# A change to a kernel

A Trainium2 kernel in raw Bass. Each change is traced through the code before it is run; then its result is given, and at the end why.

## The inputs

From the reference program:

~~~python
D_MODEL = 1024
BATCH = 1
SEQ = 1024
DEPTH = 1
DEC_BATCH = 8
DEC_SEQ = 16
PAST_LEN = 512
CHUNK = 64
RET_HEADS = 4
RET_DK = 128
RET_DV = 128
ROPE_BASE = 10000.0
ATT_HEADS = 4
ATT_HEAD_DIM = 128
IDX_HEADS = 8
IDX_DIM = 64
TOPK_MAX = 256
Q_BLOCK = 128
NUM_BUCKETS = 32
MAX_DISTANCE = 128
N_GROUPS = 4
EXPERTS_PER_GROUP = 8
N_EXPERTS = N_GROUPS * EXPERTS_PER_GROUP
TOP_E = 2
D_EXPERT = 256
ROW_BLOCK = 128
EPS = 1e-6
NEG_INF = -1e30
RET_WIDTH = RET_HEADS * RET_DV
ATT_WIDTH = ATT_HEADS * ATT_HEAD_DIM
MIX_WIDTH = RET_WIDTH + ATT_WIDTH
PROJ_SIZES = (RET_HEADS * RET_DK, RET_HEADS * RET_DK, RET_WIDTH, RET_WIDTH, ATT_WIDTH, ATT_WIDTH, ATT_WIDTH, IDX_HEADS * IDX_DIM, IDX_DIM, IDX_HEADS)
N_PROJ = 2 * RET_HEADS * RET_DK + 2 * RET_WIDTH + 3 * ATT_WIDTH + IDX_HEADS * IDX_DIM + IDX_DIM + IDX_HEADS
kernel_name = 'hybrid_retention_dsa_hmoe_stream'
_drawn_inputs = setup_inputs
def setup_inputs(seed: int = 0) -> dict:
    key = jax.random.key(seed)
    ks = jax.random.split(key, 20)
    f32 = jnp.float32
    def nrm(k, shape, scale):
        return jax.random.normal(k, shape, f32) * scale
    return {
        'x_prompt': nrm(ks[0], (BATCH, SEQ, D_MODEL), 1.0),
        'x_sample': nrm(ks[1], (DEC_BATCH, DEC_SEQ, D_MODEL), 1.0),
        'cache_attn_k': nrm(ks[2], (DEPTH, DEC_BATCH, PAST_LEN, ATT_HEADS, ATT_HEAD_DIM), 1.0),
        'cache_attn_v': nrm(ks[3], (DEPTH, DEC_BATCH, PAST_LEN, ATT_HEADS, ATT_HEAD_DIM), 1.0),
        'cache_idx_k': nrm(ks[4], (DEPTH, DEC_BATCH, PAST_LEN, IDX_DIM), 1.0),
        'state_ret': nrm(ks[5], (DEPTH, DEC_BATCH, RET_HEADS, RET_DK, RET_DV), 1.0),
        'rel_bias': nrm(ks[6], (NUM_BUCKETS, ATT_HEADS), 0.1),
        'g_mix': 1.0 + nrm(ks[7], (DEPTH, D_MODEL), 0.01),
        'w_in': nrm(ks[8], (DEPTH, D_MODEL, N_PROJ), D_MODEL ** -0.5),
        'g_ret': 1.0 + nrm(ks[9], (DEPTH, RET_WIDTH), 0.01),
        'w_out': nrm(ks[10], (DEPTH, MIX_WIDTH, D_MODEL), MIX_WIDTH ** -0.5),
        'g_ffn': 1.0 + nrm(ks[11], (DEPTH, D_MODEL), 0.01),
        'w_group': nrm(ks[12], (DEPTH, D_MODEL, N_GROUPS), D_MODEL ** -0.5),
        'b_group': nrm(ks[13], (DEPTH, N_GROUPS), 0.01),
        'w_expert_router': nrm(ks[14], (DEPTH, D_MODEL, N_GROUPS, EXPERTS_PER_GROUP), D_MODEL ** -0.5),
        'b_expert_router': nrm(ks[15], (DEPTH, N_GROUPS, EXPERTS_PER_GROUP), 0.01),
        'w_gate': nrm(ks[16], (DEPTH, N_EXPERTS, D_MODEL, D_EXPERT), D_MODEL ** -0.5),
        'w_up': nrm(ks[17], (DEPTH, N_EXPERTS, D_MODEL, D_EXPERT), D_MODEL ** -0.5),
        'w_down': nrm(ks[18], (DEPTH, N_EXPERTS, D_EXPERT, D_MODEL), D_EXPERT ** -0.5),
        'g_final': 1.0 + nrm(ks[19], (D_MODEL,), 0.01),
    }
def setup_inputs(seed=0):
    import zlib
    import numpy as np
    out = dict(_drawn_inputs(seed))
    spreads = {}
    factors = {'rel_bias': 4.443,
     'b_group': 5.485,
     'b_expert_router': 11.05,
     'g_final': 181.986,
     'g_ret': 4.652,
     'g_ffn': 2.695}
    for name, (base, spread) in spreads.items():
        noise = np.random.default_rng([zlib.crc32(name.encode()), seed]).standard_normal(out[name].shape)
        drawn = base * np.exp(spread * noise) if base else spread * noise
        out[name] = __import__('jax').numpy.asarray(drawn.astype(out[name].dtype))
    for name, factor in factors.items():
        out[name] = (out[name] * factor).astype(out[name].dtype)
    return out
~~~

## The kernel

This version passes the check below. Parts that the changes do not touch are left out, as marked.

~~~python
import math
from contextlib import ExitStack
import numpy as np
import concourse.bass as bass
from concourse import mybir
F32 = mybir.dt.float32
I32 = mybir.dt.int32
F32R = mybir.dt.float32r
ALU = mybir.AluOpType
ACT = mybir.ActivationFunctionType
AX = mybir.AxisListType.X
P = 128
D = 1024
KD = D // P
SEQ, NB, NS, PAST = 1024, 8, 16, 512
TP = SEQ // P
T = TP + 1
NTOK = T * P
RH = AH = 4
# ... lines 20 to 23 left out
NE = NG * EPG
DE = 256
CAP, ROWS = 96, 32
PARTS_OF = P // ROWS
NMAIN = NE * CAP // P
NOVER = 24
NBLK = NMAIN + NOVER
NSLOT = 5
NO_ROW = 4096
EPS = 1e-6
# ... lines 34 to 39 left out
WORDS = 53200
HEAD_W = 2 * P + 6
# ... lines 42 to 48 stand in the diff
    return TOPK_P if j < NSC - 1 else TOPK_S
def decays():
    return (1.0 - np.exp2(-5.0 - np.arange(RH))).astype(np.float64)
def slot_position(row):
    part, nth = row // ROWS, row % ROWS
# ... lines 54 to 56 left out
def last_block(e):
    return (CAP * (e + 1) - 1) // P
def const_table():
# ... lines 60 to 78 left out
    at, n = {}, 0
    for k, a in parts.items():
        at[k] = (n, n + a.shape[1])
# ... lines 82 to 94 left out
    half = P // 2
# ... lines 96 to 110 left out
LATE = CAT["before"][0]
# ... lines 112 to 114 left out
def build(nc, i_, o_):
    ctx = ExitStack()
    with ctx:
# ... lines 118 to 120 left out
        def bank(n, start=0, width=512):
            return psum[:, 512 * n + start:512 * n + start + width]
        def sem(name):
            return ctx.enter_context(nc.semaphore(name))
        top, places = [0], []
        def place(at, words, pattern=None, dtype=F32, **kw):
            places.append(at)
            a = nc.alloc_sbuf_tensor_at(f"place{len(places)}", [P, words], dtype, offset=arena_at + 4 * at, align_bytes=4)[:, :]
            return a.rearrange(pattern, **kw) if pattern else a
        def take(words, pattern=None, **kw):
            top[0] += words
            return place(top[0] - words, words, pattern, **kw)
# ... lines 133 to 138 left out
        def C(name):
            start, end = CAT[name]
            return cst[:, start:end] if start < LATE else cst_late[:, start - LATE:end - LATE]
# ... lines 142 to 147 left out
        bit, shift, one = (take(1).bitcast(I32) for _ in range(3))
        neg_i, stays = take(NSC).bitcast(I32), take(NSC).bitcast(I32)
        nabove, minus = take(NSC), take(len(BY_ACT))
        half = take(1)
        mark_h = top[0] = -(-top[0] // 8) * 8
# ... lines 153 to 155 left out
        mark = top[0]
        hT_hi = take_rounded(KD * NTOK, "p (k n) -> p k n", k=KD)
        mark_hi = top[0]
        top[0] = mark_mix
# ... lines 160 to 162 left out
        relu = [take(D)]
# ... lines 164 to 172 left out
        top[0] = mark_hi
# ... lines 174 to 184 left out
        top[0] = mark_hi + 2 * KD * 512
# ... lines 186 to 199 left out
        top[0] = mark_mix + 4 * NTOK + KD * 512
        qkT = [take(2 * P) for _ in range(2)]
        assert top[0] <= mark
        top[0] = mark_hi
# ... lines 204 to 224 left out
        top[0] = mark_hi
# ... lines 226 to 251 left out
        top[0] = mark
# ... lines 253 to 255 left out
        top[0] = LATE + 8 - LATE % 8 + 2 * KD * DE
# ... lines 257 to 263 left out
        top[0] = mark_hi
        x1 = take(T * D, "p (t d) -> p t d", t=T)
        slots = take(2 * T, "p (j t) -> p j t", j=2).bitcast(I32)
        gates = take(2 * T, "p (j t) -> p j t", j=2)
        block_frames, block_rows = (take(NBLK).bitcast(I32) for _ in range(2))
        over_meta = take(NOVER + 1).bitcast(I32)
        mark_route = top[0]
# ... lines 271 to 282 left out
        picks = take((T + 1) * NE, "p (t n) -> p t n", t=T + 1)
# ... lines 284 to 287 left out
        top_logit, first, rank, slot, beyond, row_value = (take(2 * T, "p (j t) -> p j t", j=2) for _ in range(6))
# ... lines 289 to 291 left out
        slots_f, slot_row, slot_block = (take(2 * T, "p (j t) -> p j t", j=2) for _ in range(3))
# ... lines 293 to 298 left out
        up_at = [LATE + 8 - LATE % 8] + [mark_h + 2 * KD * DE * n for n in range(3)] + [mark]
        dn_at = [mark + 2 * KD * DE, mark + 2 * KD * DE + 2 * D] + [mark_h + 6 * KD * DE + 2 * D * n for n in range(3)]
# ... lines 301 to 304 left out
        assert all(at + 2 * KD * DE <= AT_ROWS or at >= mark for at in up_at)
        w_gu, w_dn = [up(at) for at in up_at], [dn(at) for at in dn_at]
        top[0] = mark_route
        x_rows = [take(D) for _ in range(2)]
        xT = [take(D, "p (k n) -> p k n", k=KD) for _ in range(2)]
        silu6, hid = ([take(DE) for _ in range(2)] for _ in range(2))
        hidT = [take(DE, "p (k n) -> p k n", k=2) for _ in range(2)]
        y_rows = [take(D) for _ in range(2)]
        frames_now, rows_now = (take(1).bitcast(I32) for _ in range(2))
        over_at = up_at[3]
# ... lines 315 to 328 stand in the diff
        consts_in = sem("consts_in")
        x_landed, x_three_in = [sem(f"x_landed{n}") for n in range(3)], sem("x_three_in")
        w_idx_in, small_in, key_both = sem("w_idx_in"), sem("small_in"), sem("key_both")
        ssq_done, ms_done, rstd_done, h_done, tr_done, w_idx_hi = (sem(n) for n in ("ssq_done", "ms_done", "rstd_done", "h_done", "tr_done", "w_idx_hi"))
        proj1_done, proj1_read = sem("proj1_done"), sem("proj1_read")
        pool_set, route_scaled = sem("pool_set"), sem("route_scaled")
        w_idx_low, bias_vec_done, bias_out, bias_in = sem("w_idx_low"), sem("bias_vec_done"), sem("bias_out"), sem("bias_in")
        consts_late_in, both_cross, iq_zero_done = sem("consts_late_in"), sem("both_cross"), sem("iq_zero_done")
        idx_out = sem("idx_out")
        idx_done, relu_done, acc_done = sem("idx_done"), sem("relu_done"), sem("acc_done")
        dve = sem("dve")
        low_done, hi_done, lo_done = sem("low_done"), sem("hi_done"), sem("lo_done")
        pair_in = [sem(f"pair_in{n}") for n in range(2)]
# ... lines 342 to 349 left out
        s_old_in, s_new_out, state_out, s_new_done = sem("s_old_in"), sem("s_new_out"), sem("state_out"), sem("s_new_done")
# ... lines 351 to 356 left out
        bias_dram = nc.dram_tensor("bias_vectors", (AH, P, 3 * P), F32).ap()
# ... lines 358 to 361 left out
        LATE_PASS = len(passes) - 2
        assert LATE_PASS % 4 == 2 and all(SCORES[passes[u][0]] <= 512 for u in range(LATE_PASS - 3, LATE_PASS + 2))
# ... lines 364 to 369 stand in the diff
        ORDER = [0, 1, 2, 3, TP, 4, 5, 6, 7]
        GROUPS = [2 if b == TP else (b + 4) // 4 for b in ORDER]
        SAMPLE = ORDER.index(TP)
        CACHED = [0, 2, 4, 6, 1, 3, 5, 7]
        OUT_ORDER = [0, 1, 2, 3, 5, SAMPLE, 6, 7, 8]
        def out_count(i):
            return OUT_ORDER.index(i) + 1
# ... lines 377 to 388 left out
        QUERIES = [r for r in RESULTS if r[0] == "query"]
# ... lines 390 to 421 left out
        PARTS, CHOSEN = ((0, 4), (4, TP), (TP, T)), (1, 3, 4)
# ... lines 423 to 445 left out
        exp_ready, exp_done, picks_done, rank_ps, slots_done = (sem(n) for n in ("exp_ready", "exp_done", "picks_done", "rank_ps", "slots_done"))
        rows_done = sem("rows_done")
        mix_hi_done, mix_lo_done, frames_ps, frames_done = (sem(n) for n in ("mix_hi_done", "mix_lo_done", "frames_ps", "frames_done"))
# ... lines 449 to 451 left out
        x6_in = [sem(f"x6_in{n}") for n in range(2)]
        y_out = [sem(f"y_out{n}") for n in range(2)]
        xT_first, gu_ps, hid_done, hid_ps, hidT_done, dn_ps, y_act, y_dve = (sem(n) for n in (
# ... lines 455 to 462 stand in the diff
            "g_final_in", "x2_done", "out_done"))
        y7_in = [sem(f"y7_in{n}") for n in range(T - RING)]
        y7_out = [sem(f"y7_out{n}") for n in range(3)]
# ... lines 466 to 468 left out
        (wo_ps, x1_done, h2_done, h2tr_ps, h2T_done, rt_ps, rt_done) = (sem(n) for n in (
            "wo_ps", "x1_done", "h2_done", "h2tr_ps", "h2T_done", "rt_ps", "rt_done"))
        counted, tables_set, frames_set = ((slots_done, n + 1) for n in range(3))
# ... lines 472 to 477 stand in the diff
            for t in range(3):
                sp.dma_start(x_in[t], x_tile(t)).then_inc(x_landed[t], 16)
            sp.dma_start(x_three[0], x_p[3 * P:6 * P, :].rearrange("(t p) d -> p t d", p=P)).then_inc(x_three_in, 16)
# ... lines 481 to 522 left out
            for h in range(RH):
                sp.wait_ge(w_lo_done, 4 * (h + 1))
                if h + 1 < RH:
# ... lines 526 to 531 stand in the diff
                sp.dma_start(o_["ret_s"][0, :, h].rearrange("b k v -> k b v"), s_old).then_inc(s_new_out, 16)
                sp.wait_ge(s_new_out, 16 * (h + 1))
                if h + 1 < RH:
                    sp.dma_start(s_old, i_["state_ret"][0, :, h + 1].rearrange("b k v -> k b v")).then_inc(s_old_in, 16)
                if h + 2 < RH:
# ... lines 537 to 609 left out
            def load_gate_up(e):
                if e >= NSLOT:
                    sp.wait_ge(gu_ps, last_block(e - NSLOT) + 1)
# ... lines 613 to 615 left out
            def load_down(e):
                if e >= NSLOT:
                    sp.wait_ge(dn_ps, last_block(e - NSLOT) + 1)
                elif not BEFORE_FRAMES[e]:
                    sp.wait_ge(frames_ps, len(PARTS))
                sp.dma_start(w_dn[e % NSLOT], i_["w_down"][0, e].rearrange("(p k) n -> p k n", k=2)).then_inc(dn_in[e % NSLOT], 16)
# ... lines 622 to 632 stand in the diff
            load_down(2)
            sp.wait_ge(*counted)
            n_over = sp.value_load(over_meta[0:1, NOVER:NOVER + 1], min_val=0, max_val=NOVER)
            with sp.If(0 < n_over):
                sp.wait_ge(*tables_set)
                with sp.Fori(0, NOVER) as i:
                    with sp.If(i < n_over):
                        e = sp.value_load(over_meta[0:1, bass.ds(i, 1)], min_val=0, max_val=NE - 1)
                        w_g, w_u, w_d = (i_[n][0, bass.ds(e, 1)] for n in ("w_gate", "w_up", "w_down"))
# ... lines 642 to 650 left out
            for e in range(NSLOT, NE):
                load_gate_up(e)
# ... lines 653 to 661 stand in the diff
            pool.memset(half, -0.5).then_inc(pool_set, 1)
            pool.memset(iq_zero, 0.0).then_inc(pool_set, 1)
            pool.wait_ge(pool_set, 2)
            def move_low(u):
# ... lines 666 to 669 left out
                pool.dma_start(iq_pair[64:128, tiles[0]:tiles[-1] + 1, 2 * c, :], low[0:64]).then_inc(pair_in[u % 2], 16)
                pool.dma_start(iq_pair[0:64, tiles[0]:tiles[-1] + 1, 2 * c + 1, :], low[64:128]).then_inc(pair_in[u % 2], 16)
            def inverse_root(t):
                pool.wait_ge(ms_done, t + 1)
# ... lines 674 to 682 left out
            pool.dma_start(ik_hi[64:128, :], ik_hi[0:64, :]).then_inc(key_both, 16)
            pool.dma_start(ik_lo[64:128, :], ik_lo[0:64, :]).then_inc(key_both, 16)
            pool.dma_start(ikT_s[64:128, :], ikT_s[0:64, :]).then_inc(key_both, 16)
            for u in range(8, 12):
                move_low(u)
            pool.wait_ge(search_done, 1)
# ... lines 689 to 695 stand in the diff
                if n < STEPS:
                    if n >= 2:
                        pool.wait_ge(qkT_ps, n - 1)
                    pool.wait_ge(proj_rot, n + 1)
                    pool.tensor_tensor(qk_rot[b], qk_c[b], qk_s[b], ALU.add).then_inc(rot_done, 1)
# ... lines 701 to 721 left out
            pool.tensor_tensor(stays, kth_bits, stays, ALU.add).then_inc(kth_add, 1)
            for t in range(T):
                pool.wait_ge(ms_done, T + t + 1)
                pool.tensor_tensor(rstd5[:, t:t + 1], ssq5[:, t:t + 1], half, ALU.pow).then_inc(rstd_done, 1)
            pool.wait_ge(frames_done, 1)
            pool.wait_ge(h2_out[0], 16 * ((T + 1) // 2))
            pool.wait_ge(h2_out[1], 16 * (T // 2))
            def gather(e):
                if e >= 2:
                    pool.wait_ge(h2tr_ps, T + e - 1)
                pool.indirect_dma_start(x_rows[e % 2], None, h2_dram, bass.IndirectOffsetOnAxis(ap=block_frames[:, e:e + 1], axis=0),
                                        bounds_check=NTOK - 1, oob_is_err=False).then_inc(x6_in[e % 2], 16)
# ... lines 734 to 744 stand in the diff
                pool.wait_ge(*frames_set)
                with pool.Fori(0, NOVER) as i:
                    with pool.If(i < n_over):
                        pool.tensor_copy(frames_now, block_frames[:, bass.ds(i + NMAIN, 1)]).then_inc(over_now, 1)
                        pool.tensor_copy(rows_now, block_rows[:, bass.ds(i + NMAIN, 1)]).then_inc(over_now, 1)
                        pool.wait_ge(over_now, 2 * i + 2)
                        stand(pool)
                        pool.indirect_dma_start(x_over, None, h2_dram, bass.IndirectOffsetOnAxis(ap=frames_now, axis=0),
                                                bounds_check=NTOK - 1, oob_is_err=False).then_inc(x_over_in, 16)
                        pool.wait_ge(ov_act, i + STEPS + 1)
                        pool.wait_ge(ov_dve, i + STEPS + 1)
                        stand(pool)
                        pool.indirect_dma_start(expert_out, bass.IndirectOffsetOnAxis(ap=rows_now, axis=0), y_over, None,
# ... lines 758 to 773 stand in the diff
            act.dma_start(ident, i_["const"][:, 0:P]).then_inc(consts_in, 16)
            def squares(t):
                act.wait_ge(*x_in_landed(t))
                if t:
                    act.wait_ge(ssq_done, t)
                nc.scalar.activation(squared0, x_in[t], ACT.Square, accum_out=ssq[:, t:t + 1]).then_inc(ssq_done, 1)
            def high_frames(t):
                act.wait_ge(tr_done, t + 1)
                nc.scalar.copy(hT_hi[:, :, t * P:(t + 1) * P], turned_frame(t).rearrange("p (k n) -> p k n", k=KD)).then_inc(hi_done, 1)
            def high_index_weights(ks):
                for k in ks:
                    nc.scalar.copy(w_iq_hi[k], w_idx[:, k, 0:512]).then_inc(w_idx_hi, 1)
            def evicted(kind, n, c):
                g = result(kind, n, c)
                act.wait_ge(proj1_done, g + 1)
                at = 4 + g % 4
# ... lines 790 to 891 left out
            def signs(tiles):
                for j in tiles:
                    last = nc.scalar.activation(reached[j], score[j], ACT.Sign, bias=pivot.bitcast(F32)[:, j:j + 1], scale=-1.0,
                                                accum_out=minus[:, j - BY_ACT[0]:j - BY_ACT[0] + 1])
# ... lines 896 to 919 left out
            for step in range(STEPS + 3):
# ... lines 921 to 925 left out
                if step % T == 0:
# ... lines 927 to 930 left out
                    elif step:
                        high_rows(0, w4_first)
                        high_queries(0, w4_first)
                if searches:
                    act.wait_ge(pivot_done, rounds_before(step) + 1)
# ... lines 936 to 941 stand in the diff
                    output_rows(step - 2)
                if 1 <= step <= STEPS:
                    act.wait_ge(qkT_ps, step)
                    nc.scalar.copy(qkT[(step - 1) % 2], bank(6, 0, 2 * P)).then_inc(qkT_done, 1)
# ... lines 946 to 957 left out
            def attention(h):
# ... lines 959 to 972 left out
                late = lag(h)
# ... lines 974 to 1039 left out
            for t in range(T):
# ... lines 1041 to 1045 left out
                nc.scalar.activation(h2[t % 2], x1[:, t, :], ACT.Square, accum_out=ssq5[:, t:t + 1]).then_inc(ssq_done, 1)
# ... lines 1047 to 1049 left out
            def rows_first(b):
                act.wait_ge(h2tr_ps, T + b + 1)
                nc.scalar.copy(xT[b % 2][:, 0:KD // 2], bank(2).rearrange("p (k n) -> p k n", k=KD // 2)).then_inc(xT_first, 1)
            def gate_silu(b):
                act.wait_ge(gu_ps, b + 1)
                if b >= 2:
                    act.wait_ge(hid_done, b - 1)
# ... lines 1057 to 1065 stand in the diff
            with act.If(0 < n_over):
                with act.Fori(0, NOVER) as i:
                    with act.If(i < n_over):
                        act.wait_ge(ov_turned, i + STEPS + 1)
                        nc.scalar.copy(xT[0], bank(2, 0, D).rearrange("p (k n) -> p k n", k=KD)).then_inc(ov_xT, 1)
                        act.wait_ge(ov_gu, i + STEPS + 1)
# ... lines 1072 to 1078 stand in the diff
            rows_first(1)
            for b in range(NMAIN):
                gate_silu(b)
                if b >= 1:
# ... lines 1083 to 1109 stand in the diff
        def _(v):
            order = Order(dve)
            def mean_square(t):
                v.wait_ge(ssq_done, t + 1)
                nc.vector.tensor_scalar(ssq[:, t:t + 1], ssq[:, t:t + 1], 1.0 / D, EPS, ALU.mult, ALU.add).then_inc(ms_done, 1)
            def norm(t):
                if t >= 2:
                    v.wait_ge(tr_done, t - 1)
                v.wait_ge(rstd_done, t + 1)
                nc.vector.scalar_tensor_tensor(h_norm[t % 2], x_in[t], rstd[:, t:t + 1], g_mix, ALU.mult, ALU.mult).then_inc(h_done, 1)
            def low_frames(t):
                v.wait_ge(hi_done, t + 1)
                nc.vector.tensor_tensor(hT_lo[:, :, t * P:(t + 1) * P], turned_frame(t).rearrange("p (k n) -> p k n", k=KD),
                                        hT_hi[:, :, t * P:(t + 1) * P].bitcast(F32), ALU.subtract).then_inc(lo_done, 1)
# ... lines 1124 to 1127 left out
            def low(kind, n, c):
                g = result(kind, n, c)
                v.wait_ge(proj1_read, g + 1)
                at = 4 + g % 4
# ... lines 1132 to 1135 left out
                else:
# ... lines 1137 to 1140 left out
                    for m in range(2):
                        rows = slice(64 * m, 64 * m + 64)
# ... lines 1143 to 1221 left out
                    order.link(v, nc.vector.tensor_tensor(sc[:, PAST:], sc[:, PAST:], C("same"), ALU.mult))
# ... lines 1223 to 1526 left out
                                                    C("row").rearrange("p (j t) -> p j t", j=2)[:, :, tiles], ALU.is_lt, ALU.mult))
# ... lines 1528 to 1557 left out
            for t in range(T):
# ... lines 1559 to 1566 left out
                done = 0
                if t + 1 == T:
                    v.wait_ge(*last_half_ps)
                    done = 512
# ... lines 1571 to 1585 left out
            def rows_second(b):
                v.wait_ge(h2tr_ps, T + b + 1)
                nc.vector.tensor_copy(xT[b % 2][:, KD // 2:], bank(3).rearrange("p (k n) -> p k n", k=KD // 2)).then_inc(h2T_done, 1)
# ... lines 1589 to 1591 left out
            def hidden(b):
                v.wait_ge(silu_done, T * RH + b + 1)
                if b >= 2:
                    v.wait_ge(hid_ps, b - 1)
# ... lines 1596 to 1604 stand in the diff
            normed(T - 1)
            ranks(2, *PARTS[2])
            main_frames(2)
            place_frames(slice(0, NMAIN), main_values).then_inc(frames_done, 1)
            def over_count():
                L(v, tt(e_cnt, bank(5, 0, NE), C("base"), ALU.subtract))
                L(v, tt(t_thr, e_cnt.unsqueeze(2).broadcast_to([P, NE, 9]), C("thr").unsqueeze(1).broadcast_to([P, NE, 9]), ALU.is_gt))
                L(v, nc.vector.reduce_sum(e_blk, t_thr, AX))
                L(v, nc.vector.tensor_tensor_scan(e_incl, e_blk, e_blk, 0.0, ALU.add, ALU.max))
                nc.vector.tensor_copy(over_meta[:, NOVER:NOVER + 1], e_incl[:, NE - 1:NE]).then_inc(slots_done, 1)
                v.wait_ge(*counted)
            def over_slots(L):
# ... lines 1617 to 1628 left out
                rows = C("row").rearrange("p (j t) -> p j t", j=2).unsqueeze(3).broadcast_to([P, 2, T, NOVER])
# ... lines 1630 to 1639 left out
            with v.If(0 < n_over):
# ... lines 1641 to 1643 left out
                with v.Fori(0, NOVER) as i:
                    with v.If(i < n_over):
                        v.wait_ge(ov_silu, i + STEPS + 1)
                        nc.vector.tensor_tensor(hid[0], bank(0, DE, DE), silu6[0], ALU.mult).then_inc(ov_hid, 1)
                        v.wait_ge(ov_hid_ps, i + STEPS + 1)
# ... lines 1649 to 1679 stand in the diff
            def turn_frames(t):
                pe.wait_ge(h_done, t + 1)
                if t >= 4:
                    pe.wait_ge(lo_done, t - 3 if t < 6 else t - 1)
# ... lines 1684 to 1693 left out
            def project(kind, n, c):
                g = result(kind, n, c)
                start, w = TILES[n][0] * P, (TILES[n][1] - TILES[n][0]) * P
                rows = 72 if kind == "key" else P
# ... lines 1698 to 2026 left out
                nc.tensor.matmul(to, C("before"), picked[:, start:end, :], start=True, stop=False)
# ... lines 2028 to 2117 left out
            def down(b):
# ... lines 2119 to 2124 left out
                for half_n in range(2):
                    for k in range(2):
                        for q in range(PARTS_OF):
                            rows = slice(ROWS * q, ROWS * q + ROWS)
# ... lines 2129 to 2162 left out
            for b in range(NMAIN):
# ... lines 2164 to 2166 left out
                if b + 2 < NMAIN:
                    gathered(b + 2)
                hidden(b)
            down(NMAIN - 1)
            pe.wait_ge(mix_hi_done, T + 2 * len(ON_PE))
            pe.wait_ge(y_act, NMAIN)
            pe.wait_ge(y_dve, NMAIN)
            for n, t in enumerate(ON_PE):
                pe.wait_ge(*y_loaded(t))
                for m in range(2):
                    cols, to = slice(512 * m, 512 * m + 512), bank(2 * n + m)
                    nc.tensor.matmul(to, ident, x1[:, t, cols], start=True, stop=False)
                    for j in range(2):
                        last = nc.tensor.matmul(to, gate_diagonal[n][j], y_in[t][:, j, cols], start=False, stop=j == 1)
                last.then_inc(wo_ps, 1)
_OUT = [("y_p", (1, SEQ, D)), ("y_s", (NB, NS, D)), ("new_k_p", (1, 1, SEQ, AH, P)), ("new_v_p", (1, 1, SEQ, AH, P)),
        ("new_ki_p", (1, 1, SEQ, ID)), ("ret_p", (1, 1, RH, P, P)), ("new_k_s", (1, NB, NS, AH, P)),
        ("new_v_s", (1, NB, NS, AH, P)), ("new_ki_s", (1, NB, NS, ID)), ("ret_s", (1, NB, RH, P, P))]
def program(nc, arrays):
    i_ = {n: nc.dram_tensor(f"in_{n}", a.shape, F32, kind="ExternalInput").ap() for n, a in arrays.items()}
    o_ = {n: nc.dram_tensor(f"out_{n}", s, F32, kind="ExternalOutput").ap() for n, s in _OUT}
# ... lines 2188 to 2197 left out
~~~

## The check

Each version is built for the chip and then run in the instruction-level simulator with its race detector on. The run must end, and the outputs must be finite and agree with the reference within bounds. A version can fail by a data race, a semaphore race, a deadlock, NaN or inf, wrong values, a read of memory that it has not written, or a refusal by the build. The simulator fills memory that was never written with NaN and refuses most reads of bytes that still belong to an earlier tile.

## Change 1, to the kernel above

~~~diff
--- before.py
+++ after.py
@@ -42,7 +42,13 @@
 BY_DVE, BY_ACT = (0, 1, 2), (3, 4, 5, 6)
 RING = 4
 EARLY = 5
-ON_PE, LAST_ORDER = (1, 3, 5, 7), (0, 2, 1, 4, 3, 6, 5, 7, 8)
+CUT = NMAIN - 3
+LATE_BLOCKS = range(CUT, NMAIN)
+NLATE = len(LATE_BLOCKS)
+ON_PE = (5, 6, 7, TP)
+BEFORE_HIDDEN, BEFORE_ROWS, BEFORE_LAST = (0, 1), (2,), (3,)
+EARLY_SQUARES = 2
+ON_DVE = tuple(t for t in range(T) if t not in ON_PE)
 STEPS = RH * T
 ATT_SPLITS, ATT_GROUPS = 6, T + 3
 def topk(j):
@@ -315,14 +321,21 @@
         w_gu_over, w_dn_over = up(up_at[4]), dn(over_at)
         x_over, y_over = place(over_at + 2 * D, D), place(over_at + 3 * D, D)
         assert over_at + 4 * D <= AT_ROWS
-        top[0] = mark_h
-        y_in = [take(2 * D, "p (j d) -> p j d", j=2) for _ in range(T)]
-        assert top[0] <= mark
-        top[0] = mark_route
+        late_x1 = [take(D) for _ in range(2)] + [x_rows[1]] * (NLATE - 2)
+        late_picks, late_others = take(3 * NLATE, "p (n m) -> p n m", n=NLATE), take(2 * NLATE, "p (m n) -> p m n", m=2).bitcast(I32)
+        late_rows, late_second, late_absent, late_frame = (take(NLATE) for _ in range(4))
+        late_write = take(NLATE).bitcast(I32)
+        pick_values = take(6 * T, "p (j t m) -> p j t m", j=2, t=T)
+        assert top[0] <= WORDS
+        def y_of(b):
+            return x_rows[0] if b == CUT + 2 else y_rows[b % 2]
+        y_in = [place(at, 2 * D, "p (j d) -> p j d", j=2) for at in (
+            up_at[2], up_at[2] + 2 * D, dn_at[2], up_at[3], up_at[3] + 2 * D, dn_at[3], up_at[4], up_at[4] + 2 * D, dn_at[4])]
+        other_rows = [place(up_at[1] + D * n, D) for n in range(NLATE)]
         gate_diagonal = [[xT[1][:, 2 * n + j, :] for j in range(2)] for n in range(len(ON_PE))]
-        out_rows = [rows[:, 0, :] for rows in y_in]
-        squared = take(D)
-        ssq7, rstd7 = take(T), take(T)
+        out_rows = [rows[:, 0, :] for rows in y_in] + other_rows
+        squared = xT[0].rearrange("p k n -> p (k n)")
+        ssq7, rstd7 = take(T + NLATE), take(T + NLATE)
         g_final = place(up_at[0] + 2 * KD * DE, D)
         assert up_at[0] + 2 * KD * DE + D <= mark_h
         back_to(mark)
@@ -364,6 +377,10 @@
         def score_banks(u, start, width):
             return bank(7 if u == LATE_PASS else 2 * (u % 4), start, width)
         expert_out = nc.dram_tensor("expert_out", (2 * NTOK, D), F32).ap()
+        late_rows_out = nc.dram_tensor("late_expert_out", (2 * NTOK, D), F32).ap()
+        zeros = relu[0]
+        x1_dram = nc.dram_tensor("residual_frames", (NTOK, D), F32).ap()
+        pick_table = nc.dram_tensor("picks", (2 * NTOK, 3), F32).ap()
         h2_dram = nc.dram_tensor("normed_frames", (NTOK, D), F32).ap()
         BIG = 2.0 ** 100
         ATT = P ** -0.5
@@ -455,8 +472,10 @@
             "xT_first", "gu_ps", "hid_done", "hid_ps", "hidT_done", "dn_ps", "y_act", "y_dve"))
         def y_loaded(t):
             return (y7_in[t], 16) if t < T - RING else (cache_in[t - T + RING], 16 * (LATE_VALUES // RING) * AH + 16)
-        def x2_after(x):
-            return sum(0 if t in ON_PE else 2 for t in LAST_ORDER[:x + 1])
+        LAST = list(ON_DVE) + list(ON_PE[:-1]) + [T + n for n in range(NLATE)] + [TP]
+        SUMMED = [t for t in LAST if t not in ON_PE]
+        def summed(t):
+            return x2_done, SUMMED.index(t) + 1
         over_now = sem("over_now")
         w_over_in, x_over_in, over_out = sem("w_over_in"), sem("x_over_in"), sem("over_out")
         g_final_in, x2_done, out_done = (sem(n) for n in (
@@ -472,6 +491,13 @@
         ov_turned, ov_xT, ov_gu, ov_silu, ov_hid, ov_hid_ps, ov_hidT, ov_dn, ov_act, ov_dve = (
             qkT_ps, qkT_done, sc_ps, o_done, sc_done, o_ps, var_done, u_ps, mix_done, on_done)
         ov_frames = (mix_ps, STEPS + 1)
+        pick_gates_set, late_cleared, others_ready = ((picks_done, CHOSEN[-1] + 1 + n) for n in range(3))
+        own_done = (lo_done, T)
+        x1_out, picks_out = s_new_out, (x_three_in, 16 + 16)
+        late_picks_in, late_x1_in = ((pair_in[n], 32 * 6 + 16 * NLATE) for n in range(2))
+        others_in = (key_both, 48 + 32 * NLATE)
+        late_out = (x6_in[0], 16 * (NMAIN // 2) + 16 * NLATE)
+        zeroed = (idx_out, 32 + 32)
         block = ctx.enter_context(nc.Block())
         @block.sync
         def _(sp):
@@ -526,6 +552,10 @@
                     load_head_weights(h + 1)
                 else:
                     load_attention_weights(0, w4_first, ("aq", "ak", "av"))
+                if h < 2:
+                    sp.wait_ge(pool_set, 4)
+                    empty = late_rows_out if h else expert_out
+                    sp.dma_start(empty.rearrange("(n p) d -> p n d", p=P), zeros.unsqueeze(1).broadcast_to([P, 2 * T, D])).then_inc(zeroed[0], 16)
                 sp.wait_ge(state_done, TP * (h + 1))
                 sp.dma_start(o_["ret_p"][0, 0, h], state[(T * h + TP - 1) % 2]).then_inc(state_out, 16)
                 sp.wait_ge(s_new_done, h + 1)
@@ -622,11 +652,13 @@
             load_gate_up(0)
             for t in range(TP):
                 sp.wait_ge(h2_done, t + 1)
+                sp.dma_start(x1_dram[t * P:(t + 1) * P, :], x1[:, t, :]).then_inc(x1_out, 16)
                 sp.dma_start(h2_dram[t * P:(t + 1) * P, :], h2[t % 2]).then_inc(h2_out[t % 2], 16)
             sp.wait_ge(wo_ps, T)
             load_gate_up(1)
             load_down(0)
             sp.wait_ge(h2_done, T)
+            sp.dma_start(x1_dram[TP * P:, :], x1[:, TP, :]).then_inc(x1_out, 16)
             sp.dma_start(h2_dram[TP * P:, :], h2[TP % 2]).then_inc(h2_out[TP % 2], 16)
             load_down(1)
             load_gate_up(2)
@@ -653,9 +685,19 @@
                 load_down(e)
                 if e == NSLOT:
                     sp.dma_start(g_final, i_["g_final"].rearrange("(a n) -> a n", a=1).partition_broadcast(P).rearrange("p a n -> p (a n)")).then_inc(g_final_in, 16)
-            sp.wait_ge(y_out[0], 16 * NMAIN // 2)
-            sp.wait_ge(y_out[1], 16 * NMAIN // 2)
+            sp.wait_ge(y_out[0], 16 * ((CUT + 1) // 2))
+            sp.wait_ge(y_out[1], 16 * (CUT // 2))
             for t in range(T):
+                if t == 3:
+                    sp.wait_ge(gu_ps, last_block(28) + 1)
+                if t == 5:
+                    sp.wait_ge(dn_ps, last_block(28) + 1)
+                if t == 6:
+                    sp.wait_ge(gu_ps, last_block(29) + 1)
+                if t == TP:
+                    sp.wait_ge(dn_ps, last_block(29) + 1)
+                    sp.wait_ge(y_out[0], 16 * (NMAIN // 2))
+                    sp.wait_ge(y_out[1], 16 * (NMAIN // 2))
                 sp.dma_start(y_in[t], expert_out.rearrange("(j t p) d -> t p j d", j=2, p=P)[t]).then_inc(y_loaded(t)[0], 16)
         @block.gpsimd
         def _(pool):
@@ -689,7 +731,8 @@
             pool.wait_ge(idx_out, 32)
             pool.wait_ge(bias_out, 16)
             pool.memset(q_zero, 0.0).then_inc(pool_set, 1)
-            pool.wait_ge(pool_set, 3)
+            pool.memset(zeros, 0.0).then_inc(pool_set, 1)
+            pool.wait_ge(pool_set, 4)
             pool.wait_ge(consts_late_in, 16)
             for n in range(STEPS + 1):
                 h, t, b = n // T, n % T, n % 2
@@ -734,11 +777,12 @@
             def scatter(e):
                 pool.wait_ge(y_act, e + 1)
                 pool.wait_ge(y_dve, e + 1)
-                pool.indirect_dma_start(expert_out, bass.IndirectOffsetOnAxis(ap=block_rows[:, e:e + 1], axis=0), y_rows[e % 2], None,
+                pool.indirect_dma_start(late_rows_out if e >= CUT else expert_out, bass.IndirectOffsetOnAxis(ap=block_rows[:, e:e + 1], axis=0), y_of(e), None,
                                         bounds_check=2 * NTOK - 1, oob_is_err=False).then_inc(y_out[e % 2], 16)
             gather(0)
             gather(1)
             pool.wait_ge(frames_done, 2)
+            pool.wait_ge(*zeroed)
             pool.wait_ge(*counted)
             n_over = pool.value_load(over_meta[0:1, NOVER:NOVER + 1], min_val=0, max_val=NOVER)
             with pool.If(0 < n_over):
@@ -758,16 +802,63 @@
                                                 bounds_check=2 * NTOK - 1, oob_is_err=False).then_inc(over_out, 16)
                         pool.wait_ge(over_out, 16 * i + 16)
                         stand(pool)
+            def late_frames(n):
+                b = CUT + n
+                if n == 2:
+                    pool.wait_ge(h2tr_ps, T + NMAIN)
+                pool.indirect_dma_start(late_x1[n], None, x1_dram, bass.IndirectOffsetOnAxis(ap=block_frames[:, b:b + 1], axis=0),
+                                        bounds_check=NTOK - 1, oob_is_err=False).then_inc(late_x1_in[0], 16)
+            def picks_of(n):
+                b = CUT + n
+                pool.indirect_dma_start(late_picks[:, n, :], None, pick_table, bass.IndirectOffsetOnAxis(ap=block_rows[:, b:b + 1], axis=0),
+                                        bounds_check=2 * NTOK - 1, oob_is_err=False).then_inc(late_picks_in[0], 16)
+            def other_picks(n, late):
+                pool.indirect_dma_start(other_rows[n], None, late_rows_out if late else expert_out,
+                                        bass.IndirectOffsetOnAxis(ap=late_others[:, late, n:n + 1], axis=0),
+                                        bounds_check=2 * NTOK - 1, oob_is_err=False).then_inc(others_in[0], 16)
+            def root(x):
+                pool.wait_ge(ssq_done, 2 * T + x + 1)
+                pool.tensor_scalar(ssq7[:, x:x + 1], ssq7[:, x:x + 1], 1.0 / D, EPS, ALU.mult, ALU.add).then_inc(ms_done, 1)
+                pool.wait_ge(ms_done, 2 * T + x + 1)
+                pool.tensor_tensor(rstd7[:, x:x + 1], ssq7[:, x:x + 1], half, ALU.pow).then_inc(rstd_done, 1)
             for b in range(2, NMAIN + 5):
                 if b < NMAIN:
                     gather(b)
+                if b == NMAIN:
+                    pool.wait_ge(*picks_out)
+                    pool.wait_ge(*late_cleared)
+                    pool.wait_ge(x1_out, 16 * RH + 16 * T)
+                    for n in range(NLATE):
+                        picks_of(n)
+                    late_frames(0)
+                    late_frames(1)
+                if b == NMAIN + 3:
+                    for n in range(2, NLATE):
+                        late_frames(n)
+                    pool.wait_ge(*others_ready)
+                    pool.wait_ge(gu_ps, NMAIN)
+                    pool.wait_ge(y_out[0], 16 * ((CUT + 1) // 2))
+                    pool.wait_ge(y_out[1], 16 * (CUT // 2))
+                    for n in range(NLATE):
+                        other_picks(n, 0)
                 if b >= 5:
                     scatter(b - 5)
-            for t in range(T):
-                pool.wait_ge(ssq_done, 2 * T + t + 1)
-                pool.tensor_scalar(ssq7[:, t:t + 1], ssq7[:, t:t + 1], 1.0 / D, EPS, ALU.mult, ALU.add).then_inc(ms_done, 1)
-                pool.wait_ge(ms_done, 2 * T + t + 1)
-                pool.tensor_tensor(rstd7[:, t:t + 1], ssq7[:, t:t + 1], half, ALU.pow).then_inc(rstd_done, 1)
+            for x in range(T + NLATE):
+                root(x)
+                if x == 2:
+                    for m in range(2):
+                        pool.wait_ge(y_out[m], 16 * (NMAIN // 2))
+                    pool.wait_ge(others_in[0], 48 + 16 * NLATE)
+                if 2 <= x < 2 + NLATE:
+                    other_picks(x - 2, 1)
+            for m in range(3):
+                pool.wait_ge(y7_out[m], 16 * ((TP + 2 - m) // 3))
+            y_p = o_["y_p"].rearrange("a s d -> (a s) d")
+            for n in range(NLATE):
+                pool.wait_ge(out_done, TP + n + 1)
+                pool.indirect_dma_start(y_p, bass.IndirectOffsetOnAxis(ap=late_write[:, n:n + 1], axis=0), out_rows[T + n], None,
+                                        bounds_check=SEQ - 1, oob_is_err=False).then_inc(late_out[0], 16)
+            pool.wait_ge(*late_out)
         @block.scalar
         def _(act):
             act.dma_start(g_mix, i_["g_mix"][0:1, :].partition_broadcast(P).rearrange("p a n -> p (a n)")).then_inc(consts_in, 16)
@@ -936,6 +1027,8 @@
                     signs(BY_ACT[:2])
                 if step >= 3:
                     n = step - 3
+                    if n == 3 * T:
+                        act.wait_ge(*zeroed)
                     act.wait_ge(mix_ps, n + 1)
                     nc.scalar.activation(mixT[:, n // T, n % T * P:(n % T + 1) * P], bank(7, 0, P), ACT.Copy).then_inc(mix_done, 1)
                 if 2 <= step <= STEPS + 1:
@@ -1057,9 +1150,22 @@
                 nc.scalar.activation(silu6[b % 2], bank(b % 2, 0, DE), ACT.Silu).then_inc(silu_done, 1)
             def rows_out(b):
                 act.wait_ge(dn_ps, b + 1)
-                if b >= 2:
+                if b == CUT + 2:
+                    act.wait_ge(h2tr_ps, T + b)
+                elif b >= 2:
                     act.wait_ge(y_out[b % 2], 16 * (b // 2))
-                nc.scalar.copy(y_rows[b % 2][:, 0:512], bank(6)).then_inc(y_act, 1)
+                nc.scalar.copy(y_of(b)[:, 0:512], bank(6)).then_inc(y_act, 1)
+            def square(x):
+                t = LAST[x]
+                if t in ON_PE:
+                    act.wait_ge(wo_ps, T + ON_PE.index(t) + 1)
+                    rows = bank(2 * ON_PE.index(t), 0, D)
+                else:
+                    act.wait_ge(*summed(t))
+                    rows = x1[:, t, :] if t < T else late_x1[t - T]
+                if x:
+                    act.wait_ge(ssq_done, 2 * T + x)
+                nc.scalar.activation(squared, rows, ACT.Square, accum_out=ssq7[:, x:x + 1]).then_inc(ssq_done, 1)
             exponentials()
             act.wait_ge(*counted)
             n_over = act.value_load(over_meta[0:1, NOVER:NOVER + 1], min_val=0, max_val=NOVER)
@@ -1072,7 +1178,8 @@
                         nc.scalar.activation(silu6[0], bank(0, 0, DE), ACT.Silu).then_inc(ov_silu, 1)
                         act.wait_ge(ov_dn, i + STEPS + 1)
                         nc.scalar.copy(y_over[:, 0:512], bank(6)).then_inc(ov_act, 1)
-            act.wait_ge(frames_done, 3)
+            act.wait_ge(*pick_gates_set)
+            act.dma_start(pick_table.rearrange("(j t p) m -> p (j t) m", j=2, p=P), pick_values.rearrange("p j t m -> p (j t) m")).then_inc(picks_out[0], 16)
             act.wait_ge(h2_out[0], 16 * ((T + 1) // 2))
             act.wait_ge(h2_out[1], 16 * (T // 2))
             rows_first(0)
@@ -1083,27 +1190,23 @@
                     rows_out(b - 1)
                 if b + 2 < NMAIN:
                     rows_first(b + 2)
+            act.wait_ge(gu_ps, NMAIN)
+            for x in range(EARLY_SQUARES):
+                square(x)
             rows_out(NMAIN - 1)
-            act.wait_ge(gu_ps, NMAIN)
             for n, t in enumerate(ON_PE):
                 for j in range(2):
                     nc.scalar.activation(gate_diagonal[n][j], ident, ACT.Copy, scale=gates[:, j, t:t + 1]).then_inc(mix_hi_done, 1)
             y_p, y_s = o_["y_p"].rearrange("a s d -> (a s) d"), o_["y_s"].rearrange("b s d -> (b s) d")
-            for x in range(T + 3):
-                if x < T:
-                    t = LAST_ORDER[x]
-                    if t in ON_PE:
-                        act.wait_ge(wo_ps, T + ON_PE.index(t) + 1)
-                        rows = bank(2 * ON_PE.index(t), 0, D)
-                    else:
-                        act.wait_ge(x2_done, x2_after(x))
-                        rows = x1[:, t, :]
-                    act.wait_ge(ssq_done, 2 * T + x)
-                    nc.scalar.activation(squared, rows, ACT.Square, accum_out=ssq7[:, x:x + 1]).then_inc(ssq_done, 1)
-                if x >= 3:
-                    t = LAST_ORDER[x - 3]
-                    act.wait_ge(out_done, x - 2)
-                    act.dma_start(y_p[t * P:(t + 1) * P, :] if t < TP else y_s, out_rows[t]).then_inc(y7_out[(x - 3) % 3], 16)
+            def store(x):
+                t = LAST[x]
+                act.wait_ge(out_done, x + 1)
+                act.dma_start(y_p[t * P:(t + 1) * P, :] if t < TP else y_s, out_rows[t]).then_inc(y7_out[min(x, TP) % 3], 16)
+            for x in range(EARLY_SQUARES, T + NLATE + 3):
+                if x < T + NLATE:
+                    square(x)
+                if x >= 3 and LAST[x - 3] < T:
+                    store(x - 3)
             for n in range(3):
                 act.wait_ge(y7_out[n], 16 * (T // 3))
         @block.vector
@@ -1596,9 +1699,11 @@
                 nc.vector.tensor_tensor(hid[b % 2], bank(b % 2, DE, DE), silu6[b % 2], ALU.mult).then_inc(hid_done, 1)
             def rows_out(b):
                 v.wait_ge(dn_ps, b + 1)
-                if b >= 2:
+                if b == CUT + 2:
+                    v.wait_ge(h2tr_ps, T + b)
+                elif b >= 2:
                     v.wait_ge(y_out[b % 2], 16 * (b // 2))
-                nc.vector.tensor_scalar(y_rows[b % 2][:, 512:D], bank(7), 1.0, None, ALU.mult).then_inc(y_dve, 1)
+                nc.vector.tensor_scalar(y_of(b)[:, 512:D], bank(7), 1.0, None, ALU.mult).then_inc(y_dve, 1)
             ranks(1, *PARTS[1])
             logits(T - 1)
             choose(3, *CHOICES[3])
@@ -1649,31 +1754,96 @@
                         nc.vector.tensor_copy(hidT[0], bank(4, 0, DE).rearrange("p (k n) -> p k n", k=2)).then_inc(ov_hidT, 1)
                         v.wait_ge(ov_dn, i + STEPS + 1)
                         nc.vector.tensor_scalar(y_over[:, 512:D], bank(7), 1.0, None, ALU.mult).then_inc(ov_dve, 1)
+            v.wait_ge(frames_done, 3)
+            L(v, nc.vector.scalar_tensor_tensor(rank, row_value, 0.0, slot_block, ALU.is_lt, ALU.mult))
+            nc.vector.tensor_copy(pick_values[:, :, :, 0], gates)
+            for j in range(2):
+                nc.vector.tensor_copy(pick_values[:, j, :, 2], rank[:, 1 - j])
+                last = nc.vector.tensor_copy(pick_values[:, j, :, 1], gates[:, 1 - j])
+            last.then_inc(pick_gates_set[0], 1)
+            def late_index():
+                L(v, nc.vector.tensor_copy(late_rows, block_rows[:, CUT:NMAIN]))
+                L(v, ts(late_second, late_rows, float(NTOK), -2.0 * NTOK, ALU.is_ge, ALU.mult))
+                L(v, ts(late_absent, late_rows, 2.0 * NTOK, 8.0 * NTOK, ALU.is_ge, ALU.mult))
+                L(v, nc.vector.scalar_tensor_tensor(late_rows, late_rows, float(NTOK), late_second, ALU.add, ALU.add))
+                L(v, tt(late_rows, late_rows, late_absent, ALU.add))
+                nc.vector.tensor_copy(late_frame, block_frames[:, CUT:NMAIN])
+                nc.vector.memset(late_picks, 0.0)
+                nc.vector.memset(late_x1[0], 0.0)
+                nc.vector.memset(late_x1[1], 0.0).then_inc(late_cleared[0], 1)
+            def late_index_all():
+                v.wait_ge(*late_picks_in)
+                L(v, ts(late_absent, late_picks[:, :, 2], float(CUT), 2.0 * NTOK, ALU.is_ge, ALU.mult))
+                L(v, tt(late_others[:, 0], late_rows, late_absent, ALU.add))
+                L(v, ts(late_rows, late_rows, 2.0 * NTOK, None, ALU.add))
+                L(v, tt(late_others[:, 1], late_rows, late_absent, ALU.subtract))
+                for n in range(NLATE):
+                    L(v, ts(late_absent[:, n:n + 1], late_picks[:, n, 2:3], float(CUT + n), None, ALU.is_equal))
+                L(v, tt(late_second, late_second, late_absent, ALU.mult))
+                nc.vector.scalar_tensor_tensor(late_write, late_second, -4.0, late_frame, ALU.mult, ALU.add).then_inc(others_ready[0], 1)
+            def early_sum(t):
+                v.wait_ge(*y_loaded(t))
+                L(v, nc.vector.scalar_tensor_tensor(x1[:, t, :], y_in[t][:, 0, :], gates[:, 0, t:t + 1], x1[:, t, :], ALU.mult, ALU.add))
+                nc.vector.scalar_tensor_tensor(x1[:, t, :], y_in[t][:, 1, :], gates[:, 1, t:t + 1], x1[:, t, :], ALU.mult, ALU.add).then_inc(x2_done, 1)
+            def own_pick(n):
+                if n == 0:
+                    v.wait_ge(*late_x1_in)
+                    v.wait_ge(y_act, NMAIN)
+                    v.wait_ge(y_dve, NMAIN)
+                nc.vector.scalar_tensor_tensor(late_x1[n], y_of(CUT + n), late_picks[:, n, 0:1], late_x1[n], ALU.mult, ALU.add).then_inc(own_done[0], 1)
+            def other_pick(n):
+                if n == 0:
+                    v.wait_ge(*others_in)
+                v.wait_ge(own_done[0], own_done[1] + n + 1)
+                nc.vector.scalar_tensor_tensor(late_x1[n], other_rows[n], late_picks[:, n, 1:2], late_x1[n], ALU.mult, ALU.add).then_inc(x2_done, 1)
+            def scaled_rows(x):
+                t = LAST[x]
+                v.wait_ge(rstd_done, 2 * T + x + 1)
+                rows = bank(2 * ON_PE.index(t), 0, D) if t in ON_PE else x1[:, t, :] if t < T else late_x1[t - T]
+                nc.vector.scalar_tensor_tensor(out_rows[t], rows, rstd7[:, x:x + 1], g_final, ALU.mult, ALU.mult).then_inc(out_done, 1)
             v.wait_ge(h2_out[0], 16 * ((T + 1) // 2))
             v.wait_ge(h2_out[1], 16 * (T // 2))
             rows_second(0)
             rows_second(1)
             for b in range(NMAIN):
+                if b + 1 == NMAIN:
+                    for t in BEFORE_HIDDEN:
+                        early_sum(t)
                 hidden(b)
+                if b + 1 == NMAIN:
+                    late_index_all()
+                    for t in BEFORE_ROWS:
+                        early_sum(t)
                 if b >= 1:
                     rows_out(b - 1)
                 if b + 2 < NMAIN:
                     rows_second(b + 2)
                 hidden_turned(b)
+                if b == 1:
+                    late_index()
+            for t in BEFORE_LAST:
+                early_sum(t)
             rows_out(NMAIN - 1)
             v.wait_ge(g_final_in, 16)
-            for x in range(T + 2):
-                if x < T and LAST_ORDER[x] not in ON_PE:
-                    t = LAST_ORDER[x]
-                    v.wait_ge(*y_loaded(t))
-                    for j in range(2):
-                        nc.vector.scalar_tensor_tensor(x1[:, t, :], y_in[t][:, j, :], gates[:, j, t:t + 1], x1[:, t, :], ALU.mult, ALU.add).then_inc(x2_done, 1)
-                        v.wait_ge(x2_done, x2_after(x) - 1 + j)
-                if x >= 2:
-                    t = LAST_ORDER[x - 2]
-                    v.wait_ge(rstd_done, 2 * T + x - 1)
-                    rows = bank(2 * ON_PE.index(t), 0, D) if t in ON_PE else x1[:, t, :]
-                    nc.vector.scalar_tensor_tensor(out_rows[t], rows, rstd7[:, x - 2:x - 1], g_final, ALU.mult, ALU.mult).then_inc(out_done, 1)
+            behind = [t for t in ON_DVE if t not in BEFORE_HIDDEN + BEFORE_ROWS + BEFORE_LAST]
+            for x, t in enumerate(behind):
+                early_sum(t)
+                scaled_rows(x)
+            done = len(behind)
+            for n in range(NLATE):
+                scaled_rows(done)
+                own_pick(n)
+                done += 1
+            while done < TP:
+                scaled_rows(done)
+                done += 1
+                if done == TP - 1:
+                    other_pick(0)
+                    other_pick(1)
+            for n in range(2, NLATE):
+                other_pick(n)
+            for x in range(TP, T + NLATE):
+                scaled_rows(x)
         @block.tensor
         def _(pe):
             pe.wait_ge(consts_in, 32)
~~~

### Trace

Step 1. Hunks in order.
- Constants: CUT, LATE_BLOCKS, NLATE, ON_DVE, EARLY_SQUARES and the BEFORE tuples are new, and ON_PE changes.
- Placement: `late_x1`, the `late_*` vectors, `pick_values` and `other_rows` are added. `y_in` moves over the weight slots, and `squared` moves to xT[0].
- DRAM: `late_expert_out`, `residual_frames` and `picks` are added; `zeros` is relu[0].
- LAST, SUMMED and `summed` replace LAST_ORDER and `x2_after`.
- Semaphore aliases are added on picks_done, lo_done, s_new_out, x_three_in, pair_in, key_both, x6_in and idx_out.
- SP: zero fills, x1 stores, and a new wait set for the y_in loads.
- Pool: a fourth pool_set, a split scatter, late gathers, roots, and late stores into y_p.
- ACT: the zeroed wait, the pick table store, squares and stores in LAST order.
- DVE: pick values, late indices, early sums, own and other picks, scaled rows.

Step 2. Numbers. NMAIN = 32*96/128 = 24, CUT = 21 and NLATE = 3. ON_PE = (5,6,7,8) and ON_DVE = (0,1,2,3,4). LAST = [0,1,2,3,4,5,6,7,9,10,11,8] and SUMMED = [0,1,2,3,4,9,10,11]. gate_diagonal still has four pairs, taking indices 0..7 of xT[1], which has KD = 8.

Step 3. Zero fills. The destination view is [128, 18, 1024], and the broadcast is [P, 2*T, D] = [128, 18, 1024]; they match. SP waits `pool_set, 4`, and the fourth increment is the memset of zeros. Pool waits `*zeroed` (64) before any scatter. Increments 33..64 of idx_out come only after pool passed `idx_out, 32`. ACT waits `*zeroed` at n = 27, before mixT[3] is written. The lines placing relu[0] and its last reader are left out, so its exact overlap stays open.

Step 4. Does the y_rows rotation hold? Block 23 goes to x_rows[0]. Its last gather was block 22, turned by PE at h2tr_ps 9+23 = 32, and both copies wait T + b = 32. Block 21 stays in y_rows[1] and block 22 in y_rows[0]; nothing later writes those, and own_pick reads them after y_act and y_dve reach 24. late_x1[2] is x_rows[1], last gathered for block 23, and `h2tr_ps, T + NMAIN` guards it.

Step 5. y_out counts. SP waits 16*11 on y_out[0] (even blocks 0..20) and 16*10 on y_out[1] (odd blocks 1..19). Scatter 22 cannot start before rows_out(22) sees y_out[0] >= 176, and scatter 21 not before y_out[1] >= 160. No later increment can fill those two waits. Scatters 21 and 23 may overlap, but only the full 192 is awaited after them.

Step 6. y_in over the weights. y_in[3..5] reach slot 3, last held by expert 28, and the loads wait gu_ps 22 and dn_ps 22. y_in[6..8] use slot 4, last held by expert 29, and wait gu_ps and dn_ps at last_block(29)+1 = 23. y_in[0..2] use slot 2, last held by expert 27, whose last block is 20; y_out[0] >= 176 implies block 20 was computed. other_rows use slot 1, expert 31, guarded by `gu_ps, NMAIN`.

Step 7. Is there a deadlock at the tail? DVE runs early_sum 4, scaled 0, scaled 1, own 0, scaled 2, own 1, scaled 3, own 2, scaled 4, 5, 6, other 0 and 1, scaled 7, other 2, scaled 8..11. ACT's square(8) needs x2_done 6, from other_pick(0). That needs scaled 6, hence square(6), and the pool gathers issued after roots 2, 3 and 4; all precede it. square(10) needs x2_done 8, after scaled 7, whose square came earlier. The chain moves.

Step 8. squared = xT[0] is first written after `gu_ps, NMAIN`, and block 22 was its last user. x1_out totals 64 + 144, awaited in full. others_in goes 48, 96, 144, and the wait for 96 stands before the second three are issued.

Step 9. y7_out. Stores x = 2, 5 and 11 increment y7_out[2]. Pool waits 16*((8+2-2)//3) = 32, meant for x = 2 and 5. Store 11 follows out_done 12, which needs root(11), and that precedes the pool wait; nothing makes store 11 wait for store 5. The Trainium skill's DMA page says completion is not FIFO per issuing engine and that two DMAs in flight on one semaphore can fill a count together. The wait is therefore loose in principle, though store 5 is issued far earlier. A possible fault.

Step 10. Late stores. A token with picks in two different late blocks is written by both: `late_second` times `is_equal(CUT + n)` removes only the second pick of the same block. The two indirect stores have no wait on each other's completion. They carry nearly equal sums, but the rows overlap. A second possible fault.

Step 11. Where do the late picks enter each frame? Scatter sends `late_rows_out if e >= CUT else expert_out`, so blocks 21, 22 and 23 never reach expert_out. Those blocks hold slots 2688..3071, which are experts 28 to 31. For a prompt frame, the tile output lacks these picks and the late store replaces its row: own pick from y_of, the other pick from whichever table, into y_p.

Step 12. Does the same repair exist for the 128 sample frames, 1024..1151? The late store targets only `y_p` with `bounds_check=SEQ - 1`, i.e. 1023. late_write is the frame number (or more), so sample rows are dropped. y_s is stored from out_rows[8], whose rows are PE's sum of x1 and the gates times y_in[8]. y_in[8] is loaded from `expert_out.rearrange(...)[t]`, and no load reads late_rows_out there. SP waits y_out at 192 before this load, which orders it after the late scatters, but they wrote another tensor. expert_out holds zeros at those rows.

Step 13. Size of the effect. 2304 picks over 32 experts give about 72 per expert, below CAP 96, and about one eighth of the 256 sample picks, some 32, fall on experts 28..31. A rank beyond the cap would go through overflow into expert_out, but the average lies below it. Each affected y_s row then lacks a whole gated expert output: finite, and far outside rounding.

Step 14. Weighing. The missing late rows in y_s occur on every schedule with ordinary routing. The shared y7_out wait and the overlapping y_p rows depend on timing or on how the detector follows indirect rows, and could be reported earlier. The forecast is wrong values in y_s, with those two races as the alternatives.

Verdict before the run: it gives wrong values (chance of passing: 13 in 100).

### Result

The version failed with a data race.

~~~text
RaceCondition: Single-core race (core 0)
WRITE(out_y_p) without proper synchronization with prior op WRITE(out_y_p) that updates x6_in0 to 208, but this WRITE only waited on x6_in0 >= 192. Both are SDMA packets (numbered per (queue, engine) ring, over the whole run, in the order their producers registered them): prior is packet #87 on SWDGE queue 0 (qPoolDynamic) engine 0; current is packet #88 on SWDGE queue 0 (qPoolDynamic) engine 0: same ring (engine 0), but no packet from #87 up to (not including) #88 carries DMB or WB, and a bit on the later packet itself orders nothing before it. Remedy: DMB or WB on the earlier packet (or one  [cut]
Prior Instruction I-1706 :  PL DMACopy out=[dt.float32@out_y_p_set:[[1024, 1024], [1, 1024]]] in=[dt.float32@place274_322_set:[[1024, 128], [1, 1024]], dt.int32@place263_311_set:[[3, 128], [1, 1]], R[Pool_val_1023_1704]] queue=qPoolDynamic mode=Copy oob_is_err=False cce_op=AluOpType.bypass single_packet=False ant_dge_precooked=False  update:S[x6_in0]+=16
Current Instruction I-1710 :  PL DMACopy out=[dt.float32@out_y_p_set:[[1024, 1024], [1, 1024]]] in=[dt.float32@place275_323_set:[[1024, 128], [1, 1024]], dt.int32@place263_311_set+1:[[3, 128], [1, 1]], R[Pool_val_1023_1708]] queue=qPoolDynamic mode=Copy oob_is_err=False cce_op=AluOpType.bypass single_packet=False ant_dge_precooked=False  update:S[x6_in0]+=16
~~~

## Trying a fix

Step 10 found it: I-1706 lifts x6_in0 to 208, while I-1710 waited only for 192. The remedy is cut. Each late store must await its predecessor. Step 9's count and step 12's missing sample rows are separate faults on this tail, mended too.

~~~diff
--- before.py
+++ after.py
@@ -333,4 +333,5 @@
             up_at[2], up_at[2] + 2 * D, dn_at[2], up_at[3], up_at[3] + 2 * D, dn_at[3], up_at[4], up_at[4] + 2 * D, dn_at[4])]
         other_rows = [place(up_at[1] + D * n, D) for n in range(NLATE)]
+        sample_late = place(dn_at[1], 2 * D, "p (j d) -> p j d", j=2)
         gate_diagonal = [[xT[1][:, 2 * n + j, :] for j in range(2)] for n in range(len(ON_PE))]
         out_rows = [rows[:, 0, :] for rows in y_in] + other_rows
@@ -472,5 +473,5 @@
             "xT_first", "gu_ps", "hid_done", "hid_ps", "hidT_done", "dn_ps", "y_act", "y_dve"))
         def y_loaded(t):
-            return (y7_in[t], 16) if t < T - RING else (cache_in[t - T + RING], 16 * (LATE_VALUES // RING) * AH + 16)
+            return (y7_in[t], 16) if t < T - RING else (cache_in[t - T + RING], 16 * (LATE_VALUES // RING) * AH + (32 if t == TP else 16))
         LAST = list(ON_DVE) + list(ON_PE[:-1]) + [T + n for n in range(NLATE)] + [TP]
         SUMMED = [t for t in LAST if t not in ON_PE]
@@ -700,4 +701,5 @@
                     sp.wait_ge(y_out[1], 16 * (NMAIN // 2))
                 sp.dma_start(y_in[t], expert_out.rearrange("(j t p) d -> t p j d", j=2, p=P)[t]).then_inc(y_loaded(t)[0], 16)
+            sp.dma_start(sample_late, late_rows_out.rearrange("(j t p) d -> t p j d", j=2, p=P)[TP]).then_inc(y_loaded(TP)[0], 16)
         @block.gpsimd
         def _(pool):
@@ -859,5 +861,5 @@
                 pool.indirect_dma_start(y_p, bass.IndirectOffsetOnAxis(ap=late_write[:, n:n + 1], axis=0), out_rows[T + n], None,
                                         bounds_check=SEQ - 1, oob_is_err=False).then_inc(late_out[0], 16)
-            pool.wait_ge(*late_out)
+                pool.wait_ge(late_out[0], late_out[1] - 16 * (NLATE - 1 - n))
         @block.scalar
         def _(act):
@@ -1202,4 +1204,6 @@
                 t = LAST[x]
                 act.wait_ge(out_done, x + 1)
+                if t == TP:
+                    act.wait_ge(y7_out[TP % 3], 16 * (TP // 3))
                 act.dma_start(y_p[t * P:(t + 1) * P, :] if t < TP else y_s, out_rows[t]).then_inc(y7_out[min(x, TP) % 3], 16)
             for x in range(EARLY_SQUARES, T + NLATE + 3):
@@ -2347,6 +2351,8 @@
                     cols, to = slice(512 * m, 512 * m + 512), bank(2 * n + m)
                     nc.tensor.matmul(to, ident, x1[:, t, cols], start=True, stop=False)
-                    for j in range(2):
-                        last = nc.tensor.matmul(to, gate_diagonal[n][j], y_in[t][:, j, cols], start=False, stop=j == 1)
+                    row_terms = [y_in[t], sample_late] if t == TP else [y_in[t]]
+                    for expert_rows in row_terms:
+                        for j in range(2):
+                            last = nc.tensor.matmul(to, gate_diagonal[n][j], expert_rows[:, j, cols], start=False, stop=j == 1 and expert_rows is row_terms[-1])
                 last.then_inc(wo_ps, 1)
 _OUT = [("y_p", (1, SEQ, D)), ("y_s", (NB, NS, D)), ("new_k_p", (1, 1, SEQ, AH, P)), ("new_v_p", (1, 1, SEQ, AH, P)),
~~~

Waits for 208, 224 and 240 order the three stores. Store 11 now follows stores 2 and 5, so its increment cannot fill Pool's wait. The sample sum gains late_rows_out's rows, loaded into w_dn[1] after both y_out counts of 192 show block 23 finished. The new risks are the doubled load on cache_in[3], counted as 32, and space reuse resting on transitive order. A further hidden fault in values remains possible, but passing is likelier. Chance of passing: 77 in 100.

The patched version passed the check.

The run confirms that the patched version passes; it was not run on a chip. The waits for 208 and 224 on `late_out` cure the race, while the one for 240 stood already and orders none of the three against another. This gives up the overlap of the three stores even where their rows are disjoint. "Each late store must await its predecessor" is too strong: only stores that name a common frame need that order. Routing settles that at run time, so the code must order every pair or let one block alone write a shared frame. The `y7_out[2]` wait and the `sample_late` hunks follow from the code, but no run tested either alone.

## Why change 1 failed

By the message and the Trainium skill's DMA page, issue order on one ring does not order two writes of the same bytes; the later one needs a wait on the earlier one's completion. Before the change, each `y_p` row was written once, by ACT's store of its tile.

On a chip the order is equally open. By the code, however, each store carries the full sum, with the two expert additions swapped, so either winner differs only by rounding.

The trace in hindsight. Step 10 found the collision and its cause, but called it "A second possible fault". Step 14 then said it would "depend on timing or on how the detector follows indirect rows". That was assumed: no wait on `late_out` stands between the stores on any schedule, and whether rows overlap depends on routing alone. Block 21 holds all of expert 28's slots and block 22 part of expert 30's, so one prompt frame that picks both, within those slots, is enough. The race detector checks during the run, whereas outputs are compared only after it, so wrong values could not be met first.

Steps 11 and 12 hold by the printed code: `y_in[TP]` is read from `expert_out` alone and late sample rows are dropped. The race stopped the run before `y_s` was compared. The patched version adds those rows through `sample_late`.

Step 9's loose count is also a real fault by the code. Store 11's increment is ordered neither after Pool's wait on `y7_out[2]` nor after both increments that it counts. It was not reported, and the patched version orders it.

To carry over. When a change adds indirect stores into one tensor with no completion wait between them, check whether a row can appear in the indices of two of them. If it can, rank that race ahead of any fault that gives finite wrong values, which shows only once the run ends and outputs are compared.
